# Modulated transformer block: gated recurrent mixer, output projection, convolutional gated MLP

A Trainium2 kernel in Tile, and a series of changes to it. Each change is traced through the code, then its result is given.

The kernel streams the projection weights through `wf` tiles, splits them into high and low `F32R` halves in `wh` and `wl`, and sums three matmuls per 128-row chunk in a PSUM bank. `run` walks the list of entries and, before each chunk, calls `split_to` for the weights ahead and `step` for at least one turn of every live generator. Those generators carry the normalizations, the recurrences, the gates and the second modulation, which `mod2_all` spreads over the projection steps by a credit counter. Tile orders the engines from the accesses, and a tag with `bufs` slots hands a slot on once all accessors of its earlier tile are done. After the output projection the code drains the generators, forms the residual and the second norm, and runs the up and down projections.

## The inputs

The reference program's inputs, by name, type and shape:

~~~text
x: float32 [1, 256, 2048]
c: float32 [1, 2048]
ctx: float32 [1, 256, 2048]
c_ctx: float32 [2048]
w_mod: float32 [1, 2048, 12288]
b_mod: float32 [1, 12288]
norm_g: float32 [1, 4, 2048]
w_in: float32 [1, 2048, 7168]
hg_lower_bounds: float32 [1, 2, 1024]
hg_norm_g: float32 [1, 1024]
rg_conv_w: float32 [1, 4, 1024]
rg_conv_b: float32 [1, 1024]
rg_wa: float32 [1, 2, 8, 128, 128]
rg_ba: float32 [1, 2, 1024]
rg_wx: float32 [1, 2, 8, 128, 128]
rg_bx: float32 [1, 2, 1024]
rg_lambda: float32 [1, 2, 1024]
w_out: float32 [1, 2048, 2048]
ffn_w_up: float32 [1, 2048, 11264]
ffn_conv_w: float32 [1, 3, 11264]
ffn_conv_b: float32 [1, 11264]
ffn_w_down: float32 [1, 5632, 2048]
~~~

## The kernel

This version passes the check below. Parts that the changes do not touch are left out, as marked.

~~~python
from contextlib import ExitStack
import numpy as np
import concourse.bass as bass
import concourse.tile as tile
from concourse import mybir
from concourse._compat import with_exitstack
F32 = mybir.dt.float32
F32R = mybir.dt.float32r
U8 = mybir.dt.uint8
AF = mybir.ActivationFunctionType
OP = mybir.AluOpType
PSUM = bass.MemoryType.PSUM
D = 2048
KC = D // 128
T = 256
NH = 8
DFF = 11 * D // 4
NJ = DFF // 128
GW = 64
GR = T // GW
EPS = 1e-6
_SM = {}
# ... lines 23 to 27 left out
SMALL = _off
EARLY = [("rx", 0), ("rx", 1), ("rx", 2), ("zf", 0), ("zb", 0), ("v", 0)]
ORDER = [("q", 0), ("zf", 1), ("zb", 1), ("rx", 3), ("v", 1), ("q", 1),
# ... lines 31 to 37 left out
BASE = {"q": 0, "zf": 8, "zb": 16, "v": 24, "g": 32, "rx": 40, "rg": 48}
# ... lines 39 to 57 left out
):
# ... lines 59 to 61 left out
    def sub(t, off, dims):
        return bass.AP(tensor=t.tensor, offset=t.offset + off, ap=[list(t.ap[0])] + dims)
    cp = ctx.enter_context(tc.tile_pool(name="cp", bufs=1))
    wp = ctx.enter_context(tc.tile_pool(name="wp", bufs=1))
    mp = ctx.enter_context(tc.tile_pool(name="mp", bufs=2))
    psm = ctx.enter_context(tc.tile_pool(name="psm", bufs=3, space=PSUM))
    psl = ctx.enter_context(tc.tile_pool(name="psl", bufs=2, space=PSUM))
    pss = ctx.enter_context(tc.tile_pool(name="pss", bufs=1, space=PSUM))
    psx = ctx.enter_context(tc.tile_pool(name="psx", bufs=1, space=PSUM))
    def mbank():
        return psm.tile([128, 512], F32, name="mb", tag="mb")
    def lbank():
        return psl.tile([128, 512], F32, name="lv", tag="lv")
    turn = {"s": 0}
    def sbank(which=None):
        if which is None:
            which = turn["s"] = 1 - turn["s"]
        return pss.tile([128, 512], F32, name="sd", tag=f"sd{which}")
    def xbank():
        return psx.tile([128, 512], F32, name="xb", tag="xb")
    sm = cp.tile([128, SMALL], F32, name="sm")
    nc.sync.dma_start(sm, small)
    def P(name, k=0, n=1):
        o = _SM[name] + k
        return sm[:, o:o + n]
    ident = cp.tile([128, 128], F32, name="ident")
    masks = cp.tile([128, 7, 128], U8, name="masks")
    sel = cp.tile([4, 2], F32, name="sel")
    ones = cp.tile([128, 1], F32, name="ones")
    dve.memset(ones, 1.0)
    entries = []
    gens = []
    halves = []
    fetched, ring = {}, {}
    state = {"next": 0, "split": 0, "fetch": 0}
    H = 1024
    LATER = object()
    BACK = ("rg_all", "mod2_all", "mod2_sum", "norms", "mix_gen", "transposes", "gate2", "second_norm", "gate_rows",
            "first_norm")
    RING = 3
    DEPTH = 4
    LEAD = 2
    def add_entry(**e):
        e["half0"] = len(halves)
        e["nh"] = e.get("nh", 2)
        halves.extend((len(entries), h) for h in range(e["nh"]))
        entries.append(e)
    def fetch(upto=None):
        while state["fetch"] < (upto or len(entries)):
            j = state["fetch"]
            if j >= RING:
                e = entries[j - RING]
                if state["next"] <= j - RING if e["nh"] == 0 else state["split"] < e["half0"] + e["nh"]:
                    return
            fetched[j] = wp.tile([128, D], F32, name="wf", tag="wf", bufs=RING)
            n = entries[j]["nh"] * H or D
            nc.sync.dma_start(fetched[j][:, :n], entries[j]["src"])
            state["fetch"] += 1
    def split_to(k, lo=dve):
        while state["split"] <= min(k, len(halves) - 1):
            j, h = halves[state["split"]]
            if j not in fetched or (entries[state["next"]]["nh"] == 0 and j > state["next"] + 1):
                return
            wh = wp.tile([128, H], F32R, name="wh", tag="wh", bufs=DEPTH)
            wl = wp.tile([128, H], F32R, name="wl", tag="wl", bufs=DEPTH)
            w = fetched[j][:, h * H:(h + 1) * H]
            if entries[j].get("hi") == "dve":
                dve.tensor_copy(wh, w)
            else:
                act.activation(wh, w, AF.Copy)
            lo.tensor_tensor(wl, w, wh.bitcast(F32), op=OP.subtract)
            ring[state["split"]] = (wh, wl)
            state["split"] += 1
            fetch()
    def step(which=None):
        later = []
        for g in which or list(gens):
            try:
                if next(g) is LATER:
                    later.append(g)
            except StopIteration:
                gens.remove(g)
        for g in later:
            try:
                next(g)
            except StopIteration:
                gens.remove(g)
    def alive(*names):
        return [g for g in gens if g.__name__ in names]
    def drain():
        while gens:
            step()
    def run(upto):
        while state["next"] < upto:
            i = state["next"]
            e = entries[i]
            for name in e.get("after", ()):
                while alive(name):
                    step(alive(name))
            for c in range(e["nt"]):
                split_to(e["half0"] + c * e["nh"] // e["nt"] + LEAD)
                if "pre" in e:
                    e["pre"](c)
                step()
                e["mm"](c, (lambda h: ring[e["half0"] + h]) if e["nh"] else fetched[i])
            if e.get("done"):
                e["done"]()
            state["next"] += 1
            fetch()
    def run_group(n):
        i = state["next"]
        ps = [entries[i + b]["view"]() for b in range(n)]
        for kc in range(KC):
            for b in range(n):
                k = entries[i + b]["half0"]
                entries[i + b]["mmk"](ps[b], kc, lambda h: ring[k + h], kc)
        for b in range(n):
            entries[i + b]["done"]()
        state["next"] += n
    def tasks_after(gen):
        gens.insert(sum(g.__name__ not in BACK for g in gens), gen)
    def add_s1(src, h, n, after, view=None, hi="act", order=range(KC)):
        box = {}
        nt = n // 128
        per = KC // nt
        def start():
            box["ps"] = mbank()[:, :n] if view is None else view()
            return box["ps"]
        def mmk(ps, kc, get, i):
            wh, wl = get(kc // 8)
            w = slice(kc % 8 * 128, (kc % 8 + 1) * 128)
            hh, hl = h["hh"][:, kc, :n], h["hl"][:, kc, :n]
            pe.matmul(ps, wh[:, w], hh, start=(i == 0), stop=False)
            pe.matmul(ps, wh[:, w], hl, start=False, stop=False)
            pe.matmul(ps, wl[:, w], hh, start=False, stop=(i == KC - 1))
        def mm(c, get):
            if c == 0:
                start()
            for i in range(c * per, (c + 1) * per):
                mmk(box["ps"], order[i], get, i)
        def done():
            g = after(box["ps"])
            if g is not None:
                tasks_after(g)
        add_entry(src=src, nt=nt, mm=mm, mmk=mmk, view=start, done=done, hi=hi)
    pre = ExitStack()
    hp = tc.tile_pool(name="hp", bufs=1, side="right")
    hpool = hp.__enter__()
    h1 = {"hh": hpool.tile([128, KC, 512], F32R, name="hh"), "hl": hpool.tile([128, KC, 512], F32R, name="hl")}
    lp_ = tc.tile_pool(name="oyp", bufs=1)
    oyp = lp_.__enter__()
    oy = oyp.tile([128, KC, T], F32, name="oy")
    ot, yt = oy[:, :NH, :], oy[:, NH:, :]
    tp = pre.enter_context(tc.tile_pool(name="tp", bufs=1))
    xt = [oy.rearrange("p (k a) t -> p k (a t)", a=2), tp.tile([128, KC // 2, 512], F32, name="xt")]
    def xk(kc, n=1):
        h, k = divmod(kc, KC // 2)
        return xt[h][:, k:k + n, :] if n > 1 else xt[h][:, k, :]
    mod1 = {}
    def add_mod1(g, q, after, whole):
        rows = 2 if whole else 4
        def mm(c, get):
            if q == 0:
                mod1["ps"] = sbank(g // 4)
            ps = mod1["ps"][0:rows, :]
            for k in range(4):
                if whole:
                    pe.matmul(ps, cs[:, :, 4 * q + k], get[:, k * 512:(k + 1) * 512],
                              start=(q == 0 and k == 0), stop=(q == 3 and k == 3))
                    continue
                wh, wl = get(k // 2)
                cc = c4[:, 4 * q + k, :]
                s = slice(k % 2 * 512, (k % 2 + 1) * 512)
                pe.matmul(ps, cc, wh[:, s], start=(q == 0 and k == 0), stop=False)
                pe.matmul(ps, cc, wl[:, s], start=False, stop=(q == 3 and k == 3))
        def done():
            if q == 3:
                tasks_after(after(mod1["ps"], sel if rows == 4 else ident[0:2, 0:2]))
        add_entry(src=wmod[g, q], nt=1, nh=0 if whole else 2, mm=mm, done=done)
    s1 = cp.tile([128, 2, KC], F32, name="s1")
    sh1 = cp.tile([128, 2, KC], F32, name="sh1")
    def mod1_sums(ps, sel):
        n = sel.shape[0]
        sb = tp.tile([4, 512], F32, name="msb", tag="msb", bufs=2)[0:n, :]
        act.activation(sb, ps[0:n, :], AF.Copy)
        yield
        if n == 4:
            yield
        for j in range(4):
            pe.matmul(ps[:, 2 * j:2 * j + 2], sb[:, j * 128:(j + 1) * 128], sel, start=True, stop=True)
        yield
        return ps[:, 0:8].rearrange("p (j w) -> p w j", w=2)
    def mod1_shift(g):
        def gen(ps, sel):
            v = yield from mod1_sums(ps, sel)
            b = P("bm", 4 * g, 4)[:, None, :].to_broadcast([128, 2, 4])
            dve.tensor_tensor(sh1[:, :, 4 * g:4 * g + 4], v, b, op=OP.add)
        return gen
    def mod1_scale(g):
        def h1_gen(ps, sel):
# ... lines 262 to 271 left out
            for kc in range(4 * g, 4 * g + 4):
                f = tp.tile([128, 512], F32, name="hf", tag="hf", bufs=2)
# ... lines 274 to 285 left out
    def add_early(g, third):
        def mm(c, get):
            wh, wl = get(0)
            b = 2 * third + c
            if g == 0:
                early[b] = (mbank, mbank, mbank, lbank, lbank, xbank)[b]()
            for k in range(4):
                kc = 4 * g + k
                w = slice(c * 512 + k * 128, c * 512 + (k + 1) * 128)
                pe.matmul(early[b], wh[:, w], h1["hh"][:, kc, :], start=(kc == 0), stop=False)
                pe.matmul(early[b], wh[:, w], h1["hl"][:, kc, :], start=False, stop=False)
                pe.matmul(early[b], wl[:, w], h1["hh"][:, kc, :], start=False, stop=(kc == KC - 1))
        def done():
            if g == 3:
                for b in range(2 * third, 2 * third + 2):
                    name, i = EARLY[b]
                    tasks_after(rx_raw(i, early[b]) if name == "rx" else raw(name, early[b]))
        add_entry(src=wearly[g, third], nt=2, nh=1, mm=mm, done=done, after=("h1_gen",))
    due = iter((15, 17, 19, 23, 25, 27, 29, 31, 32, 32, 32, 32))
    todo = [(g, third) for g in range(4) for third in range(3)]
    n = next(due)
    for i in range(32):
        g, q = divmod(i, 4)
        g, kind = divmod(g, 2)
        add_mod1(4 * kind + g, q, (mod1_shift, mod1_scale)[kind](g), i < 16)
        while todo and n == i + 1:
            add_early(*todo.pop(0))
            n = next(due, None)
    n_start = len(entries)
    afters = {
        "rx": lambda b, ps: rx_raw(b, ps), "rg": lambda b, ps: rgate_gen(b, ps), "zf": lambda h, ps: z_gen(h, 0, ps),
        "zb": lambda h, ps: z_gen(h, 1, ps), "v": lambda h, ps: v_gen(h, ps), "q": lambda h, ps: q_gen(h, ps),
        "g": lambda h, ps: g_gen(h, ps)}
    for i, (name, b) in enumerate(ORDER):
        add_s1(win[i], h1, 512 if name in ("rx", "zf", "zb", "v") else 256,
               lambda ps, name=name, b=b: afters[name](b, ps), hi="dve" if name == "rg" else "act")
    n_close = len(entries) - 2
    n_g = len(entries)
    mix = {}
    last = [0, 1, 2, 3, 4, 5, 8, 9, 10, 11, 12, 13, 14, 15, 6, 7]
    for n in range(KC):
        add_s1(wout[n], mix, 256, lambda ps, n=n: out_gen(n, ps), order=last if n == 0 else range(KC))
    n_out = len(entries)
    h2 = {}
    upbox = {}
    def up_view(j, half):
        def f():
            upbox[j, half] = (mbank, lbank)[half]()[:, :T + 2]
            return upbox[j, half]
        return f
    for j in range(NJ):
        add_s1(wup[j], h2, T + 2, lambda ps: None, view=up_view(j, 0))
        add_s1(wup[NJ + j], h2, T + 2, lambda ps, j=j: up_gen(j), view=up_view(j, 1))
    n_up = len(entries)
    dn = {}
    def down_mm(half, kc, tb, wh, wl, ns=(0, 1)):
        ah, al = dn[half * NJ + kc]
        t = slice(tb * 128, (tb + 1) * 128)
        for a, w, first, last in ((ah, wh, True, False), (ah, wl, False, False), (al, wh, False, True)):
            for n in ns:
                s = slice(n * 512, (n + 1) * 512)
                pe.matmul(dn["ps" + str(half)][tb * 2 + n], a[:, t], w[:, s],
                          start=(kc == 0 and first), stop=(kc == NJ - 1 and last))
    def add_down(half, u):
        def mm(c, get):
            kc = 2 * u + c
            if u == 0 and c == 0:
                dn["ps" + str(half)] = [lbank(), lbank(), sbank(), sbank()] if half == 0 else \
                    [xbank(), mbank(), mbank(), mbank()]
            last = u >= NJ // 2 - 2 and half == 1
            if not last:
                for tb in range(2):
                    down_mm(half, kc, tb, *get(c))
                dn.pop(half * NJ + kc)
            elif u == NJ // 2 - 2:
                dn["w", c] = get(c)
            else:
                for ns in (((0, 1),), ((0,), (1,)))[c]:
                    for k in range(4):
                        down_mm(half, NJ - 4 + k, c, *(dn["w", k] if k < 2 else get(k - 2)), ns)
                    for n in ns:
                        final(c, n)
        def pre(c):
            k = half * NJ + 2 * u + c + 2
            if k < 2 * NJ:
                act_split(k)
        def done():
            if u == NJ // 2 - 1:
                if half == 0:
                    tasks_after(down_gen())
# ... lines 376 to 381 left out
    def load_x(q):
        nc.sync.dma_start(xk(4 * q, 4), xs[:, 4 * q:4 * q + 4, :])
    load_x(0)
    nc.sync.dma_start(ident, ident_d)
    mf32 = tp.tile([128, 7 * 128], F32, name="mf32")
    cs = cp.tile([128, 2, KC], F32, name="cs")
    c4 = cp.tile([128, KC, 4], F32R, name="c4")
    sg = tp.tile([128, 32], F32, name="csg")
# ... lines 390 to 395 left out
    lb = cp.tile([128, 2 * NH], F32, name="lb")
    oml = cp.tile([128, 2 * NH], F32, name="oml")
    sp4, sp8 = P("c", 0, 16), P("c", 16, 16)
    def gate_consts():
        ss_ = tp.tile([128, 16], F32, name="lbs")
        se = tp.tile([128, 16], F32, name="lbe")
        sr = tp.tile([128, 16], F32, name="lbr")
        la = tp.tile([128, 16], F32, name="la")
        lu = tp.tile([128, 16], F32, name="lu")
        lz = tp.tile([128, 16], F32, name="lz")
        lp = tp.tile([128, 16], F32, name="lp")
# ... lines 407 to 433 left out
    dummy = cp.tile([128, 1], F32, name="dummy")
    def sqrt_table():
        act.activation(dummy, ones, AF.Sqrt)
    def rsqrt(dst, src, scale, t1, t2):
        dve.tensor_scalar(t1, src, scale, EPS, op0=OP.mult, op1=OP.add)
        act.activation(t2, t1, AF.Sqrt)
        dve.reciprocal(dst, t2)
        dve.tensor_tensor(t2, dst, dst, op=OP.mult)
        dve.scalar_tensor_tensor(t2, t2, -0.5, t1, op0=OP.mult, op1=OP.mult)
        dve.scalar_tensor_tensor(dst, t2, 1.5, dst, op0=OP.add, op1=OP.mult)
    rq = cp.tile([128, 3, 16], F32, name="rq")
    def token_sums(sqs, nb, bank=sbank):
        ps = bank()
        for b in range(nb):
            for i, sq in enumerate(sqs):
                pe.matmul(ps[:, b:b + 1], sq[:, b * 128:(b + 1) * 128], ones,
                          start=(i == 0), stop=(i == len(sqs) - 1))
        return ps[:, :nb]
    def spread(cols, nb, bank=sbank):
        ps = bank()
        for b in range(nb):
            pe.matmul(ps[:, b * 128:(b + 1) * 128], cols[:, b:b + 1].to_broadcast([128, 128]), ident,
                      start=True, stop=True)
        return ps[:, :nb * 128]
    xdone = []
    def first_norm():
        qs = tp.tile([128, 2, 512], F32, name="qs0")
        for q in range(4):
            if q < 3:
                load_x(q + 1)
            for i in range(4 * q, 4 * q + 4, 2):
                sq = tp.tile([128, 2, 512], F32, name="sq", tag="sq", bufs=2)
# ... lines 466 to 482 left out
        rb0 = tp.tile([128, 512], F32, name="rb0")
# ... lines 484 to 490 left out
    def raw(name, ps):
        o = {"zf": 0, "zb": 512, "v": 1024}[name]
        act.activation(oyf[:, o:o + 512], ps, AF.Copy)
        raws[name] = oyf[:, o:o + 512]
        return
        yield
    fdone = set()
    def rx_raw(b, ps):
        if b < 7:
            o = {0: 8, 1: 6, 2: 14, 3: 12, 4: 6, 5: 14, 6: 6}[b] * T
            t = oyf[:, o:o + 512]
        else:
            while NH - 1 not in fdone:
                yield
            t = hq.tile([128, 2, 512], F32, name="f", tag="f", bufs=1)[:, 0, :]
        act.activation(raster(t[:, :T]), colmaj(ps[:, :T]), AF.Copy)
        act.activation(t[:, T:], ps[:, T:], AF.Copy)
        rgsrc[b] = t
    def raster(t):
        return t.rearrange("p (r w) -> p w r", r=GR)
    def colmaj(t):
        return t.rearrange("p (w r) -> p w r", r=GR)
    run(n_start)
    while alive("gen", "h1_gen", "raw", "rx_raw"):
        step()
    pool.tensor_copy(masks.rearrange("p l t -> p (l t)"), mf32)
    pre.close()
    gg1 = cp.tile([128, KC], F32, name="gg1")
    s2 = cp.tile([128, KC], F32, name="s2")
    sh2 = cp.tile([128, KC], F32, name="sh2")
    mod2 = {}
    def mod2_fetch(u):
        g, kc = divmod(u, KC)
        if 8 + g < 24 and u not in mod2:
            mod2[u] = mp.tile([128, 512], F32, name="wm", tag="wm", bufs=5)
            nc.sync.dma_start(mod2[u], wmod[8 + g, kc // 4][:, (kc % 4) * 512:(kc % 4 + 1) * 512])
    def mod2_acc(g, acc):
        for kc in range(KC):
            u = KC * g + kc
            for ahead in range(5):
                mod2_fetch(u + ahead)
            w = mod2.pop(u)
            cc = cs[:, 0, kc:kc + 1]
            if kc == 0:
                dve.tensor_scalar(acc, w, cc, None, op0=OP.mult)
            else:
                dve.scalar_tensor_tensor(acc, w, cc, acc, op0=OP.mult, op1=OP.add)
            yield
    def mod2_gen():
        for g in range(12):
            acc = mp.tile([128, 512], F32, name="macc", tag="macc", bufs=2)
            yield from mod2_acc(g, acc)
            gens.append(mod2_sum(g, acc))
    def mod2_sum(g, acc):
        yield
        yield
        yield
        ps = xbank()
        for j in range(4):
            pe.matmul(ps[:, j:j + 1], acc[:, j * 128:(j + 1) * 128], ones, start=True, stop=True)
        v = rq[:, 2, 8 + g % 2 * 4:12 + g % 2 * 4]
        act.activation(v, ps[:, 0:4], AF.Copy)
        yield
        kind, k0 = divmod(g, 4)
        k0 *= 4
        d = (gg1, sh2, s2)[kind][:, k0:k0 + 4]
        dve.tensor_tensor(d, v, P("bm", 32 + 4 * g, 4), op=OP.add)
        if kind == 0:
            dve.tensor_tensor(d, d, P("g", 16 + k0, 4), op=OP.mult)
        if kind == 2:
            dve.scalar_tensor_tensor(d, d, 1.0, P("g", 32 + k0, 4), op0=OP.add, op1=OP.mult)
    def mod2_all():
        g = mod2_gen()
        due = 0.0
        while True:
            i = state["next"]
            due += 1.1 if i < n_start + 12 else 1.3 if i < n_g - NH else 0.3 if i < n_g else 1.0
            while due >= 1:
                due -= 1
                try:
                    next(g)
                except StopIteration:
                    return
            yield
    ssq = cp.tile([128, 2 * NH], F32, name="ssq")
    hp2_cm = tc.tile_pool(name="hp2", bufs=1, side="right")
    hq = hp2_cm.__enter__()
    pc = hq.tile([128, 2, T], F32, name="pc")
    pool.memset(pc, 1.0)
    wgs = {}
    def wg_fetch(b):
        if b < NH:
            wgs[b] = hq.tile([128, 4, 128], F32, name="wg", tag="wg")
            nc.sync.dma_start(wgs[b], wgate[b])
    ydone = set()
    def rg_all():
        for b in range(NH):
            while b not in rgsrc:
                yield
            yield from rg_chain(b, rgsrc[b].rearrange("p (a t) -> p a t", a=2))
            ydone.add(b)
    def rg_chain(b, x):
        xh, xl, wh, wl = (hq.tile([128, 512], F32R, name=n, tag=n) for n in ("xh", "xl", "gh", "gl"))
        wg = wgs[b].rearrange("p a n -> p (a n)")
        act.activation(wh, wg, AF.Copy)
        pool.tensor_tensor(wl, wg, wh.bitcast(F32), op=OP.subtract)
        wg_fetch(b + 1)
        xc = hq.tile([128, 2, T], F32, name="xc", tag="xc")
# ... lines 599 to 609 left out
        for d in range(2):
            k = 8 * d + b
            r, iv, th, t = (hq.tile([128, 512], F32, name=n, tag=n) for n in ("r", "iv", "th", "t"))
# ... lines 613 to 641 left out
    def rgate_gen(b, ps):
        while b not in ydone:
            yield
        gl = cp.tile([128, T], F32, name="gl", tag="gl", bufs=1)
        act.activation(raster(gl), colmaj(ps), AF.Gelu_apprx_tanh)
        yield
        pool.tensor_tensor(yt[:, b, :], yt[:, b, :], gl, op=OP.mult)
# ... lines 649 to 652 left out
    def z_gen(h, d, ps):
        if d == 0:
            hd[h] = {"f": hq.tile([128, 2, 512], F32, name="f", tag="f", bufs=1) if h else
                     oyf[:, :1024].rearrange("p (a t) -> p a t", a=2),
                     "k": hq.tile([128, 2, 512], F32, name="k", tag="k", bufs=2)}
        f, k = hd[h]["f"], hd[h]["k"]
        act.activation(k[:, d, :], ps, AF.Sigmoid, scale=-1.0)
        act.activation(f[:, d, :], ps, AF.Sigmoid)
        yield
        o, l = oml[:, 8 * d + h:8 * d + h + 1], lb[:, 8 * d + h:8 * d + h + 1]
        dve.tensor_scalar(f[:, d, :], f[:, d, :], o, l, op0=OP.mult, op1=OP.add)
        dve.tensor_scalar(k[:, d, :], k[:, d, :], o, None, op0=OP.mult)
    def v_gen(h, ps):
        if h:
            vt = hq.tile([128, 512], F32, name="vt", tag="vt")
# ... lines 668 to 674 left out
        v = hq.tile([128, 4, 128], F32, name="v", tag="v", bufs=2)
# ... lines 676 to 680 left out
    def q_gen(h, ps):
        while h and h - 1 in hd:
            yield
        q = hq.tile([128, T], F32, name="q", tag="q")
        act.activation(q, ps, AF.Sigmoid)
        yield
        dve.tensor_tensor(q, q, ps, op=OP.mult)
        yield from tree(h, q)
    def tree(h, q):
        f, k, v = hd[h]["f"], hd[h]["k"], hd[h]["v"]
        qa = hq.tile([128, 2, T], F32, name="qa", tag="qa")
        ks = hq.tile([128, T], F32, name="ks", tag="kc", bufs=3)
        ad = hq.tile([128, 2, 128], F32, name="ad", tag="ad")
# ... lines 694 to 707 left out
        def join(i):
            dve.copy_predicated(ad, masks[:, i:i + 1, :].to_broadcast([128, 2, 128]), levs.pop(i))
        levs = {}
        for i in range(10):
# ... lines 712 to 729 left out
            if i < 7:
                kv = sub(k, 0, [[2 * hh, n], [512 + hh, 2], [1, hh]])
                qv = sub(qa, hh, [[2 * hh, n], [T - hh, 2], [1, hh]])
                kc[i] = hq.tile([128, T], F32, name="kc", tag="kc", bufs=3)
                qc[i] = hq.tile([128, T], F32, name="qc", tag="qc", bufs=3)
# ... lines 735 to 741 left out
                tn = hq.tile([128, 2, n], F32, name=f"tn{i}", tag=f"tn{i % 2}")
# ... lines 743 to 778 left out
    def head_norm(h0, n):
        s = slice(2 * h0, 2 * (h0 + n))
        rsqrt(rso[:, s], ssq[:, s], 1.0 / 128, rq[:, 0, s], rq[:, 1, s])
    rso = cp.tile([128, 2 * NH], F32, name="rso")
    def g_gen(h, ps):
        sg = cp.tile([128, T], F32, name="gl", tag="gl", bufs=1)
        act.activation(sg, ps, AF.Silu)
        while h not in normed:
            yield
        dve.scalar_tensor_tensor(ot[:, h, :], ot[:, h, :], P("hg", h), sg, op0=OP.mult, op1=OP.mult)
        pb = spread(rso[:, 2 * h:2 * h + 2], 2)
        dve.tensor_tensor(ot[:, h, :], ot[:, h, :], pb, op=OP.mult)
    normed, hdone = set(), set()
    def norms():
        while NH - 2 not in hdone:
            yield
        yield
        head_norm(0, NH - 1)
        normed.update(range(NH - 1))
        while NH - 1 not in hdone:
            yield
        yield
        head_norm(NH - 1, 1)
        normed.add(NH - 1)
# ... lines 803 to 807 left out
    mix_cm = tc.tile_pool(name="mixp", bufs=1)
    mixp = mix_cm.__enter__()
    mix["hh"] = mixp.tile([128, KC, T], F32R, name="mh")
    mix["hl"] = mixp.tile([128, KC, T], F32R, name="ml")
    def mix_split(k):
        a, b = (raster, colmaj) if k < NH else ((lambda x: x), (lambda x: x))
        hi, lo, v = a(mix["hh"][:, k, :]), a(mix["hl"][:, k, :]), b(oy[:, k, :])
        act.activation(hi, v, AF.Copy)
        (pool if k % 3 == 1 else dve).tensor_tensor(lo, v, hi.bitcast(F32), op=OP.subtract)
    def mix_gen():
        for k in (0, 1, 2, 3, 4, 5, 8, 9, 10, 11, 12, 13, 14, 15):
            mix_split(k)
            if k % 4 == 3:
                yield
    gens.append(mix_gen())
    run(n_g)
    while alive("g_gen", "mix_gen"):
        step()
    mix_split(6)
    mix_split(7)
    hp.__exit__(None, None, None)
    def transposes():
        for tb in range(2):
            for q in range(4):
                pt = sbank()
                for j in range(4):
                    pe.transpose(pt[:, j * 128:(j + 1) * 128], x1[:, 4 * q + j, tb * 128:(tb + 1) * 128], ident)
                act.activation(x1t[:, tb, q * 512:(q + 1) * 512], pt, AF.Copy)
                yield
    def act_split(k):
        kc = k % NJ
        ah, al = (ap_.tile([128, T], F32R, name=n, tag=n, bufs=4) for n in ("ah", "al"))
        act.activation(ah, actt[:, kc, :], AF.Copy)
        dve.tensor_tensor(al, actt[:, kc, :], ah.bitcast(F32), op=OP.subtract)
        dn[k] = (ah, al)
    def up_gen(j):
        while not normed2:
            yield
        t = upp.tile([128, 2, T], F32, name="ut", tag="ut", bufs=2)
        u = mp.tile([128, 512], F32, name="macc", tag="macc", bufs=2).rearrange("p (w t) -> p w t", w=2)
        b = upp.tile([128, 2, 2], F32, name="ub", tag="ub", bufs=2)
        for w in range(2):
            ch = w * NJ + j
            p = upbox.pop((j, w))
            dve.tensor_tensor(u[:, w, :], p[:, :T], rb2, op=OP.mult)
            dve.tensor_scalar(b[:, w, 0:1], p[:, T:T + 1], -1.0, None, op0=OP.mult)
            dve.scalar_tensor_tensor(b[:, w, 1:2], b[:, w, 0:1], fws[:, ch:ch + 1], P("fb", ch), op0=OP.mult, op1=OP.add)
            act.activation(t[:, w, :], u[:, w, :], AF.Identity, bias=b[:, w, 1:2], scale=P("fw", 2 * NJ + ch))
        yield
        for w in range(2):
            ch = w * NJ + j
            dve.scalar_tensor_tensor(t[:, w, 1:], u[:, w, :T - 1], P("fw", ch), t[:, w, 1:], op0=OP.mult, op1=OP.add)
            dve.scalar_tensor_tensor(t[:, w, :T - 1], u[:, w, 1:], P("fw", 4 * NJ + ch), t[:, w, :T - 1],
                                     op0=OP.mult, op1=OP.add)
            e = t[:, w, 0::T - 1]
            w02 = sub(sm, _SM["fw"] + ch, [[4 * NJ, 2]])
            dve.scalar_tensor_tensor(e, w02, b[:, w, 0:1], e, op0=OP.mult, op1=OP.add)
        yield
        act.activation(t[:, 0, :], t[:, 0, :], AF.Gelu_apprx_tanh)
        pool.tensor_tensor(actt[:, j, :], t[:, 0, :], t[:, 1, :], op=OP.mult)
    xq = ctx.enter_context(tc.tile_pool(name="xq", bufs=1, side="right"))
    h2_cm = tc.tile_pool(name="h2p", bufs=1, side="right")
    h2p = h2_cm.__enter__()
    x1 = xq.tile([128, KC, T], F32, name="x1")
    nc.sync.dma_start(x1, xr)
    op_cm = tc.tile_pool(name="op", bufs=1, side="right")
    opp = op_cm.__enter__()
    mg = oy
    sacc = opp.tile([128, T], F32, name="sacc")
    sqs = {}
    def out_gen(n, ps):
        sqs[n] = opp.tile([128, T], F32, name="sqm", tag="sqm", bufs=2) if n else sacc
        act.activation(sqs[n], ps, AF.Square)
        if 0 < n < KC - 1:
            pool.tensor_tensor(sacc, sacc, sqs[n], op=OP.add)
        if n < KC - 1:
            act.activation(mg[:, n, :], ps, AF.Identity, scale=gg1[:, n:n + 1])
        else:
            sqs["last"] = ps
        return
        yield
    run(n_out - 1)
    fws = masks.rearrange("p l t -> p (l t)").bitcast(F32)[:, :2 * NJ]
    pool.tensor_tensor(fws, P("fw", 0, 2 * NJ), P("fw", 2 * NJ, 2 * NJ), op=OP.add)
    pool.tensor_tensor(fws, fws, P("fw", 4 * NJ, 2 * NJ), op=OP.add)
    pool.tensor_scalar(fws, fws, -1.0, None, op0=OP.mult)
    h2["hh"] = h2p.tile([128, KC, T + 2], F32R, name="h2h")
    h2["hl"] = h2p.tile([128, KC, T + 2], F32R, name="h2l")
    v = sh2[:, :, None].to_broadcast([128, KC, 2])
    act.activation(h2["hh"][:, :, T:], v, AF.Copy)
    dve.tensor_tensor(h2["hl"][:, :, T:], v, h2["hh"][:, :, T:].bitcast(F32), op=OP.subtract)
    run(n_out)
    split_to(entries[n_out + 2]["half0"] - 2)
    sqrt_table()
    drain()
    rb = opp.tile([128, T], F32, name="rb2")
    c = rq[:, :, 0:2]
    rsqrt(c[:, 0, :], token_sums([sacc, sqs[KC - 1]], 2), 1.0 / D, c[:, 1, :], c[:, 2, :])
    pb = spread(c[:, 0, :], 2)
    def residual(eng, ks, r=rb):
        s = slice(ks[0], ks[-1] + 1)
        eng.tensor_tensor(mg[:, s, :], mg[:, s, :], r[:, None, :].to_broadcast([128, len(ks), T]), op=OP.mult)
        eng.tensor_tensor(x1[:, s, :], x1[:, s, :], mg[:, s, :], op=OP.add)
    def scaled(ks):
        for n in ks:
            act.activation(h2["hh"][:, n, :T], x1[:, n, :], AF.Identity, scale=s2[:, n:n + 1])
            dve.scalar_tensor_tensor(h2["hl"][:, n, :T], x1[:, n, :], s2[:, n:n + 1],
                                     h2["hh"][:, n, :T].bitcast(F32), op0=OP.mult, op1=OP.subtract)
    residual(dve, range(0, 1), pb)
    act.activation(rb, pb, AF.Copy)
    residual(pool, range(10, 13))
    residual(dve, range(1, 2))
    scaled(range(0, 1))
    act.activation(mg[:, KC - 1, :], sqs["last"], AF.Identity, scale=gg1[:, KC - 1:])
    residual(dve, range(2, 3))
    scaled(range(1, 2))
    residual(dve, range(3, 5))
    scaled(range(2, 3))
    split_to(entries[n_out + 2]["half0"] - 1, lo=pool)
    residual(pool, range(13, 16))
    residual(dve, range(5, 7))
    scaled(range(3, 5))
    residual(dve, range(7, 10))
    scaled(range(5, 16))
    for ks in (range(0, 4), range(4, 8), range(8, 12), range(12, 16)):
        s = slice(ks[0], ks[-1] + 1)
        act.activation(mg[:, s, :], x1[:, s, :], AF.Square)
        if ks[0]:
            pool.tensor_tensor(mg[:, 0:4, :], mg[:, 0:4, :], mg[:, s, :], op=OP.add)
        if ks[0] == 4:
            split_to(entries[n_out + 2]["half0"] + 0)
    qs = mp.tile([128, 512], F32, name="macc", tag="macc", bufs=2)
    pool.tensor_tensor(qs, mg[:, 0:2, :].rearrange("p k t -> p (k t)"), mg[:, 2:4, :].rearrange("p k t -> p (k t)"),
                       op=OP.add)
    normed2 = []
    def second_norm():
        yield
        yield
        yield
        c = rq[:, :, 2:4]
        rsqrt(c[:, 0, :], token_sums([qs[:, :T], qs[:, T:]], 2), 1.0 / D, c[:, 1, :], c[:, 2, :])
        yield
        act.activation(rb2, spread(c[:, 0, :], 2), AF.Copy)
        normed2.append(1)
    gens.append(second_norm())
    run_group(2)
    rb2 = cp.tile([128, T], F32, name="gl", tag="gl", bufs=1)
    op_cm.__exit__(None, None, None)
    mix_cm.__exit__(None, None, None)
    lp_.__exit__(None, None, None)
    ap_ = ctx.enter_context(tc.tile_pool(name="ap", bufs=1, reuse_waits="tile"))
    x1t = ap_.tile([128, 2, D], F32, name="x1t")
    actt = ap_.tile([128, NJ, T], F32, name="actt")
    x1f = x1.rearrange("p k t -> p (k t)")
    gacc = x1f[:, :D]
    up_cm = tc.tile_pool(name="upp", bufs=1, reuse_waits="tile")
    upp = up_cm.__enter__()
    run(n_out + 4)
    gens.append(transposes())
    run(n_out + 12)
    def gate2():
        due = 0.0
        for g in range(4):
            for _ in mod2_acc(12 + g, gacc[:, g * 512:(g + 1) * 512]):
                due += 2.0
                while due >= 1:
                    due -= 1
                    yield
    gens.append(gate2())
    run(n_up - 2)
    act_split(0)
    act_split(1)
    run(n_up)
    drain()
    up_cm.__exit__(None, None, None)
    h2_cm.__exit__(None, None, None)
    dp = ctx.enter_context(tc.tile_pool(name="dp", bufs=1, reuse_waits="tile"))
    gt = dp.tile([128, D], F32, name="gt")
    yg = dp.tile([128, 2, D], F32, name="yg")
    gr = yg[:, 1, :]
    st, base = rso[:, 0:8], rso[:, 8:10]
    def gate_rows():
        nc.sync.dma_start(gt, rows[0:1, :].to_broadcast([128, D]))
        nc.sync.dma_start(gr, rows[1:2, :].to_broadcast([128, D]))
        yield
        for n in range(4):
            s = slice(n * 512, (n + 1) * 512)
            ps = mbank()
            pe.matmul(ps, ones.to_broadcast([128, 128]), gacc[:, s], start=True, stop=True)
            dve.tensor_tensor(gt[:, s], ps, gt[:, s], op=OP.add)
            dve.scalar_tensor_tensor(gt[:, s], gt[:, s], -0.5, gr[:, s], op0=OP.mult, op1=OP.mult)
            yield
    def square(half, tb, n):
        sq = dp.tile([128, 512], F32, name="sqd", tag="sqd", bufs=2)
        k = tb * 4 + half * 2 + n
        act.activation(sq, dn["ps" + str(half)][tb * 2 + n], AF.Square, accum_out=st[:, k:k + 1])
    def gated(half, tb, n):
        s = slice(half * 1024 + n * 512, half * 1024 + (n + 1) * 512)
        dve.tensor_tensor(yg[:, tb, s], dn["ps" + str(half)][tb * 2 + n], gt[:, s], op=OP.mult)
    def down_gen():
        for i in range(4):
            gated(0, *divmod(i, 2))
            yield
            square(0, *divmod(i, 2))
        yield
        for tb in range(2):
            a = base[:, tb:tb + 1]
            dve.tensor_scalar(a, st[:, 4 * tb:4 * tb + 1], 1.0 / D, EPS, op0=OP.mult, op1=OP.add)
            dve.scalar_tensor_tensor(a, st[:, 4 * tb + 1:4 * tb + 2], 1.0 / D, a, op0=OP.mult, op1=OP.add)
# ... lines 1017 to 1046 left out
def _cols(a):
    a = np.asarray(a)
    return a.reshape(-1, 128).T
def _blocks(w):
    k, n = w.shape
    return w.reshape(k // 128, 128, n // 128, 128).transpose(2, 1, 0, 3).reshape(n // 128, 128, k)
# ... lines 1053 to 1079 left out
_INS = ["small", "xs", "xr", "rows", "wmod", "wearly", "win", "wout", "wup", "wdn", "wgate", "ident", "masks", "sel"]
def kernel(**inputs):
# ... lines 1082 to 1088 left out
    for name in _INS:
        a = np.ascontiguousarray(laid[name])
        arrays[f"in_{name}_dram"] = a
        args.append(nc.dram_tensor(f"in_{name}_dram", a.shape, _mybir.dt.from_np(a.dtype), kind="ExternalInput").ap())
    args.append(nc.dram_tensor("out_0_dram", (T, D), _mybir.dt.float32, kind="ExternalOutput").ap())
# ... lines 1094 to 1098 left out
~~~

## The check

Each version is built for the chip and then run in the instruction-level simulator with its race detector on. The run must end, and the outputs must be finite and agree with the reference within bounds. A version can fail by a data race (a PSUM bank conflict among them), a semaphore race, a deadlock, NaN or inf, wrong values, a read of memory that it has not written, or a refusal by the build. The simulator fills memory that was never written with NaN and refuses most reads of bytes that still belong to an earlier tile. Tile gives a tile its slot at its first write; tiles of one tag take their slots in the order in which the code first writes them, while other ready work may be reordered; a deadlock over slots is found when the kernel is built.

## Change 1, to the kernel above

~~~diff
--- before.py
+++ after.py
@@ -519,28 +519,43 @@
     s2 = cp.tile([128, KC], F32, name="s2")
     sh2 = cp.tile([128, KC], F32, name="sh2")
     mod2 = {}
-    def mod2_fetch(u):
-        g, kc = divmod(u, KC)
-        if 8 + g < 24 and u not in mod2:
-            mod2[u] = mp.tile([128, 512], F32, name="wm", tag="wm", bufs=5)
-            nc.sync.dma_start(mod2[u], wmod[8 + g, kc // 4][:, (kc % 4) * 512:(kc % 4 + 1) * 512])
+    summed = set()
+    units = [(2 * p + d, kc) for p in range(6) for kc in range(KC) for d in range(2)]
+    units += [(g, kc) for g in range(12, 16) for kc in range(KC)]
+    def mod2_fetch(i):
+        if i < len(units) and i not in mod2:
+            g, kc = units[i]
+            mod2[i] = mp.tile([128, 512], F32, name="wm", tag="wm", bufs=4)
+            nc.sync.dma_start(mod2[i], wmod[8 + g, kc // 4][:, (kc % 4) * 512:(kc % 4 + 1) * 512])
+    def mod2_unit(i, acc, shared):
+        kc = units[i][1]
+        for ahead in range(4):
+            mod2_fetch(i + ahead)
+        w = mod2.pop(i)
+        cc = cs[:, 0, kc:kc + 1]
+        if shared and kc:
+            act.activation(w, w, AF.Copy, scale=cc)
+            pool.tensor_tensor(acc, acc, w, op=OP.add)
+        elif shared:
+            pool.tensor_scalar(acc, w, cc, None, op0=OP.mult)
+        elif kc == 0:
+            dve.tensor_scalar(acc, w, cc, None, op0=OP.mult)
+        else:
+            dve.scalar_tensor_tensor(acc, w, cc, acc, op0=OP.mult, op1=OP.add)
     def mod2_acc(g, acc):
         for kc in range(KC):
-            u = KC * g + kc
-            for ahead in range(5):
-                mod2_fetch(u + ahead)
-            w = mod2.pop(u)
-            cc = cs[:, 0, kc:kc + 1]
-            if kc == 0:
-                dve.tensor_scalar(acc, w, cc, None, op0=OP.mult)
-            else:
-                dve.scalar_tensor_tensor(acc, w, cc, acc, op0=OP.mult, op1=OP.add)
+            mod2_unit(KC * g + kc, acc, False)
             yield
     def mod2_gen():
-        for g in range(12):
-            acc = mp.tile([128, 512], F32, name="macc", tag="macc", bufs=2)
-            yield from mod2_acc(g, acc)
-            gens.append(mod2_sum(g, acc))
+        for p in range(6):
+            acc = [mp.tile([128, 512], F32, name="macc", tag="macc", bufs=3) for _ in range(2)]
+            for j in range(2 * KC):
+                mod2_unit(2 * KC * p + j, acc[j % 2], j % 2)
+                yield
+            for d in range(2):
+                gens.append(mod2_sum(2 * p + d, acc[d]))
+            while 2 * p + 1 not in summed:
+                yield
     def mod2_sum(g, acc):
         yield
         yield
@@ -548,6 +563,7 @@
         ps = xbank()
         for j in range(4):
             pe.matmul(ps[:, j:j + 1], acc[:, j * 128:(j + 1) * 128], ones, start=True, stop=True)
+        summed.add(g)
         v = rq[:, 2, 8 + g % 2 * 4:12 + g % 2 * 4]
         act.activation(v, ps[:, 0:4], AF.Copy)
         yield
@@ -844,7 +860,7 @@
         while not normed2:
             yield
         t = upp.tile([128, 2, T], F32, name="ut", tag="ut", bufs=2)
-        u = mp.tile([128, 512], F32, name="macc", tag="macc", bufs=2).rearrange("p (w t) -> p w t", w=2)
+        u = mp.tile([128, 512], F32, name="macc", tag="macc", bufs=3).rearrange("p (w t) -> p w t", w=2)
         b = upp.tile([128, 2, 2], F32, name="ub", tag="ub", bufs=2)
         for w in range(2):
             ch = w * NJ + j
@@ -936,7 +952,7 @@
             pool.tensor_tensor(mg[:, 0:4, :], mg[:, 0:4, :], mg[:, s, :], op=OP.add)
         if ks[0] == 4:
             split_to(entries[n_out + 2]["half0"] + 0)
-    qs = mp.tile([128, 512], F32, name="macc", tag="macc", bufs=2)
+    qs = mp.tile([128, 512], F32, name="macc", tag="macc", bufs=3)
     pool.tensor_tensor(qs, mg[:, 0:2, :].rearrange("p k t -> p (k t)"), mg[:, 2:4, :].rearrange("p k t -> p (k t)"),
                        op=OP.add)
     normed2 = []
~~~

The change runs the first twelve `mod2` column groups in pairs, one accumulated on `dve` and one through `act` and `pool`, with three `macc` slots, four `wm` slots and a wait on `summed`. Two things are to be checked: whether `gg1` and `sh2` are completely written before their first readers at the pace of `mod2_all`, and whether every reused `macc` slot has its earlier readers issued first.

`BASE` numbers seven kinds of eight blocks and `EARLY` takes six, so 50 entries lie between `n_start` and `n_g`: 26 of four chunks and 24 of two, 152 steps. The last eight entries take at most 32, leaving 120 steps at 1.1 or more, 132 credits. A pair spends 32 credits and its wait at most eight, because the sums issue their matmuls in the fourth step after being appended. `gg1` needs two pairs, 73 credits and five steps, and `out_gen` reads it past `n_g`. `sh2` needs 153; nine more credits at 0.3 and 30 output chunks at 1.0 make 171 before `v = sh2[:, :, None]`. Both are complete.

`summed.add(g)` follows the four matmuls on `acc`, and sum `2 * p + 1` is stepped second, so both sums have issued when the loop ends. The next pair takes the third `macc` slot and one whose readers are all issued. `second_norm` reads `qs` before `normed2` lets `up_gen` write `u`. Every reused slot has its readers ahead.

Verdict: it passes the check.

Result: the version passed the check.

## Change 2, on top of change 1

~~~diff
--- before.py
+++ after.py
@@ -519,7 +519,6 @@
     s2 = cp.tile([128, KC], F32, name="s2")
     sh2 = cp.tile([128, KC], F32, name="sh2")
     mod2 = {}
-    summed = set()
     units = [(2 * p + d, kc) for p in range(6) for kc in range(KC) for d in range(2)]
     units += [(g, kc) for g in range(12, 16) for kc in range(KC)]
     def mod2_fetch(i):
@@ -554,8 +553,6 @@
                 yield
             for d in range(2):
                 gens.append(mod2_sum(2 * p + d, acc[d]))
-            while 2 * p + 1 not in summed:
-                yield
     def mod2_sum(g, acc):
         yield
         yield
@@ -563,7 +560,6 @@
         ps = xbank()
         for j in range(4):
             pe.matmul(ps[:, j:j + 1], acc[:, j * 128:(j + 1) * 128], ones, start=True, stop=True)
-        summed.add(g)
         v = rq[:, 2, 8 + g % 2 * 4:12 + g % 2 * 4]
         act.activation(v, ps[:, 0:4], AF.Copy)
         yield
~~~

The change removes the `summed` set and the loop in `mod2_gen` that waits on it, so the next pair of groups starts without that wait. Two things are to be checked: whether the `mod2_sum` matmuls reading a pair's `macc` tiles are issued before the next pair's first write needs their slots, and whether `gg1` and `sh2` are completely written before their first readers.

Pair 0 fills two `macc` tiles in units 0 to 31. The next credit appends both `mod2_sum` generators and, in the same resume, writes pair 1's first tile through `dve`. One credit later `pool.tensor_scalar(acc, w, cc, None, op0=OP.mult)` first writes the second. The sums yield three times and issue their matmuls in the fourth step after being appended, so this fourth tile meets `bufs=3` full, with pair 0 unread.

Pool's instructions keep their written order here, under `tc.manual_schedule()`, and Pool stops there. The `wm` tiles of units 33, 35 and 37 end in Pool and stay, so at most one of four slots still turns and the `wm` DMAs on `nc.sync` soon stop. Pair 0's matmuls stand on `pe` behind other matmuls, fed in part through Pool, where `rg_chain` splits `xl`. The write waits for the sums, and the sums for work behind the write.

`gg1` and `sh2` need 64 and 128 units, in time by code order, but the build deadlocks over `macc` first.

Verdict: it deadlocks.

Result: the version deadlocked.

~~~text
DeadlockException: Deadlock detected!
Tile macc_2181 (needed by I-2238, InstTensorScalarPtr from kernel.py::539) is waiting for a slot of tag 'macc' (without tag= or offset=, a tile's tag is its name) of pool 'mp' (bufs=3); all of that tag's slots are held by macc_1186, macc_1187, macc_2180.
Tile wm_2317 (needed by I-2318, InstDMACopy from kernel.py::528) is waiting for a slot of tag 'wm' (without tag= or offset=, a tile's tag is its name) of pool 'mp' (bufs=4); all of that tag's slots are held by wm_2128, wm_2182, wm_2259, wm_2285.
If the tiles on a line above must be live at the same time, raise bufs= for their tag or give some of them another tag.
  line 1106, in kernel: with _tile.TileContext(nc) as tc:
~~~

## Change 3, on top of change 1

~~~diff
--- before.py
+++ after.py
@@ -519,7 +519,6 @@
     s2 = cp.tile([128, KC], F32, name="s2")
     sh2 = cp.tile([128, KC], F32, name="sh2")
     mod2 = {}
-    summed = set()
     units = [(2 * p + d, kc) for p in range(6) for kc in range(KC) for d in range(2)]
     units += [(g, kc) for g in range(12, 16) for kc in range(KC)]
     def mod2_fetch(i):
@@ -554,8 +553,6 @@
                 yield
             for d in range(2):
                 gens.append(mod2_sum(2 * p + d, acc[d]))
-            while 2 * p + 1 not in summed:
-                yield
     def mod2_sum(g, acc):
         yield
         yield
@@ -563,7 +560,6 @@
         ps = xbank()
         for j in range(4):
             pe.matmul(ps[:, j:j + 1], acc[:, j * 128:(j + 1) * 128], ones, start=True, stop=True)
-        summed.add(g)
         v = rq[:, 2, 8 + g % 2 * 4:12 + g % 2 * 4]
         act.activation(v, ps[:, 0:4], AF.Copy)
         yield
@@ -580,7 +576,7 @@
         due = 0.0
         while True:
             i = state["next"]
-            due += 1.1 if i < n_start + 12 else 1.3 if i < n_g - NH else 0.3 if i < n_g else 1.0
+            due += 1.3 if i < n_start + 12 else 1.5 if i < n_g - NH else 0.3 if i < n_g else 1.0
             while due >= 1:
                 due -= 1
                 try:
~~~

The change removes the `summed` wait from `mod2_gen` and raises the first two pacing rates in `mod2_all` to 1.3 and 1.5. Two things are to be checked: whether `gg1` and `sh2` are completely written before `out_gen` and the `h2` tail read them, and whether the `mod2_sum` matmuls on a pair's `macc` tiles precede the next pair's writes that need those slots.

`gg1` comes from groups 0 to 3, 64 units, and `sh2` from groups 4 to 7, 64 more. `BASE` and `EARLY` leave 50 entries and 152 steps before `n_g`, at least 120 of them at 1.3 or 1.5, which is 156 credits. `out_gen` and the `h2` tail read past `n_g`, so in code order both tiles are complete.

After unit 31 one resume appends both sums and writes pair 1's first `macc` tile; the next credit has `pool.tensor_scalar` write the second. The sums reach their matmuls four steps on, after five or more further units. Three slots therefore hold pair 0's two unread tiles and pair 1's first when the fourth is due.

Pool, whose instructions keep their written order here under `tc.manual_schedule()`, halts at that write. The `wm` tiles of units 33, 35 and 37 wait with it, so at most one of four slots still turns and the `wm` DMAs on `nc.sync` soon halt. The sum matmuls stand on `pe` behind steps that Pool feeds. The faster pace does not shorten the three yields, and the circle closes as a deadlock.

Verdict: it deadlocks.

Result: the version deadlocked.

~~~text
DeadlockException: Deadlock detected!
Tile macc_2046 (needed by I-2083, InstTensorScalarPtr from kernel.py::539) is waiting for a slot of tag 'macc' (without tag= or offset=, a tile's tag is its name) of pool 'mp' (bufs=3); all of that tag's slots are held by macc_1186, macc_1187, macc_2045.
Tile wm_2113 (needed by I-2114, InstDMACopy from kernel.py::528) is waiting for a slot of tag 'wm' (without tag= or offset=, a tile's tag is its name) of pool 'mp' (bufs=4); all of that tag's slots are held by wm_1968, wm_2047, wm_2081, wm_2084.
If the tiles on a line above must be live at the same time, raise bufs= for their tag or give some of them another tag.
  line 1106, in kernel: with _tile.TileContext(nc) as tc:
~~~

## Change 4, on top of change 1

~~~diff
--- before.py
+++ after.py
@@ -580,7 +580,7 @@
         due = 0.0
         while True:
             i = state["next"]
-            due += 1.1 if i < n_start + 12 else 1.3 if i < n_g - NH else 0.3 if i < n_g else 1.0
+            due += 1.3 if i < n_start + 12 else 1.5 if i < n_g - NH else 0.3 if i < n_g else 1.0
             while due >= 1:
                 due -= 1
                 try:
~~~

The change raises the first two pacing rates in `mod2_all` to 1.3 and 1.5 and keeps the `summed` wait in `mod2_gen`. Two things are to be checked: whether the `summed` wait still places each pair's `mod2_sum` matmuls before the next writes to their `macc` slots, and whether `gg1` and `sh2` are completely written before their first readers, counting the steps spent waiting.

The loop `while 2 * p + 1 not in summed` tests a set, and `summed.add(g)` runs only after the four matmuls that read `acc`. Credits spent meanwhile resume the loop and yield again, issuing no unit. The two sums are appended in order and both reach their matmuls in the fourth later step, where `mod2_all` is stepped ahead of them, so pair `p + 1` starts in the fifth at the earliest. Its two first writes need two of three `macc` slots: one is free, the other's readers are issued. In `wm`, unit i prefetches unit i + 3 after the reads of unit i - 1, four tiles for four slots at any rate. The reuse holds.

Four waiting steps at 1.5 spend at most six credits, and the appending step at most two. `gg1` thus needs 32 + 8 + 32 + 1 = 73 credits and `sh2` 153, each plus five steps. Of the 152 steps before `n_g`, at least 120 run at 1.3 or more, 156 credits, and 15 output entries add 30. `out_gen` reads `gg1` past `n_g`, and `sh2` is read after `run(n_out - 1)`. Both are complete.

Verdict: it passes the check.

Result: the version passed the check.

## Change 5, to the kernel above

~~~diff
--- before.py
+++ after.py
@@ -330,13 +330,16 @@
     upbox = {}
     def up_view(j, half):
         def f():
-            upbox[j, half] = (mbank, lbank)[half]()[:, :T + 2]
+            upbox[j, half] = (mbank, xbank if j == 2 else lbank)[half]()[:, :T + 2]
             return upbox[j, half]
         return f
     for j in range(NJ):
         add_s1(wup[j], h2, T + 2, lambda ps: None, view=up_view(j, 0))
         add_s1(wup[NJ + j], h2, T + 2, lambda ps, j=j: up_gen(j), view=up_view(j, 1))
     n_up = len(entries)
+    for i, lead in enumerate(((3, 3), (3, 3), (4, 5), (6, 7))):
+        entries[n_out - 4 + i]["lead"] = lead
+    GROUP = 4
     dn = {}
     def down_mm(half, kc, tb, wh, wl, ns=(0, 1)):
         ah, al = dn[half * NJ + kc]
~~~

The change moves the second up-projection accumulator of `j == 2` from `lbank` to `xbank`, stores `lead` pairs on the last four output-projection entries and defines `GROUP`. Two things are to be checked: whether the single `xb` slot's readers, `up_gen(2)` included, are issued before its next tile is written, and whether `split_to` stays within the `DEPTH` slots of `wh` and `wl` with those entries.

`psx` has one `xb` slot. Its earlier tiles in the modulation are those of `mod2_sum`, each read by `act.activation(v, ps[:, 0:4], AF.Copy)`, and `drain()` empties `gens` before the up projection. Entry `n_out + 5` opens the tile for `j == 2`; 258 columns fit its 512-column bank, and its first matmul has `start`. `up_gen(2)` reads it through `upbox.pop((j, w))` with two `dve` operations. The next `xbank()` is in `add_down` with `half == 1`, behind `run(n_up)` and a second `drain()`. `gate2` issues no sum, and `transposes` and `second_norm` use `sbank`. The slot's readers are all ahead of its next write. `lv` loses one user, so its two slots serve one tile fewer.

`run` calls `split_to(e["half0"] + c * e["nh"] // e["nt"] + LEAD)` with `LEAD = 2`; it never reads `lead`, and nothing reads `GROUP`. For the last four output entries chunk c has halves c, c + 1 and c + 2 live, since the matmuls on half c - 1 are already issued. Three halves fit `DEPTH = 4` in `wh` and in `wl`.

Verdict: it passes the check.

Result: the version passed the check.

## Change 6, on top of change 5

~~~diff
--- before.py
+++ after.py
@@ -101,6 +101,7 @@
     RING = 3
     DEPTH = 4
     LEAD = 2
+    more = {"halves": ()}
     def add_entry(**e):
         e["half0"] = len(halves)
         e["nh"] = e.get("nh", 2)
@@ -168,15 +169,16 @@
                 e["done"]()
             state["next"] += 1
             fetch()
-    def run_group(n):
-        i = state["next"]
-        ps = [entries[i + b]["view"]() for b in range(n)]
+    def run_group(n, between):
+        es = entries[state["next"]:state["next"] + n]
+        ps = [e["view"]() for e in es]
         for kc in range(KC):
-            for b in range(n):
-                k = entries[i + b]["half0"]
-                entries[i + b]["mmk"](ps[b], kc, lambda h: ring[k + h], kc)
-        for b in range(n):
-            entries[i + b]["done"]()
+            between(kc)
+            for a, b in ((0, 0), (1, 0), (0, 1)):
+                for p, e in zip(ps, es):
+                    e["mmp"](p, kc, a, b, ring[e["half0"] + kc // 8][a], kc == 0 and a + b == 0, kc == KC - 1 and b == 1)
+        for e in es:
+            e["done"]()
         state["next"] += n
     def tasks_after(gen):
         gens.insert(sum(g.__name__ not in BACK for g in gens), gen)
@@ -194,6 +196,8 @@
             pe.matmul(ps, wh[:, w], hh, start=(i == 0), stop=False)
             pe.matmul(ps, wh[:, w], hl, start=False, stop=False)
             pe.matmul(ps, wl[:, w], hh, start=False, stop=(i == KC - 1))
+        def mmp(ps, kc, a, b, w, first, last):
+            pe.matmul(ps, w[:, kc % 8 * 128:(kc % 8 + 1) * 128], h[("hh", "hl")[b]][:, kc, :n], start=first, stop=last)
         def mm(c, get):
             if c == 0:
                 start()
@@ -203,7 +207,7 @@
             g = after(box["ps"])
             if g is not None:
                 tasks_after(g)
-        add_entry(src=src, nt=nt, mm=mm, mmk=mmk, view=start, done=done, hi=hi)
+        add_entry(src=src, nt=nt, mm=mm, mmp=mmp, view=start, done=done, hi=hi)
     pre = ExitStack()
     hp = tc.tile_pool(name="hp", bufs=1, side="right")
     hpool = hp.__enter__()
@@ -844,7 +848,7 @@
         dve.tensor_tensor(al, actt[:, kc, :], ah.bitcast(F32), op=OP.subtract)
         dn[k] = (ah, al)
     def up_gen(j):
-        while not normed2:
+        while not normed2 or j > 1 and j - 2 not in updone:
             yield
         t = upp.tile([128, 2, T], F32, name="ut", tag="ut", bufs=2)
         u = mp.tile([128, 512], F32, name="macc", tag="macc", bufs=2).rearrange("p (w t) -> p w t", w=2)
@@ -868,6 +872,7 @@
         yield
         act.activation(t[:, 0, :], t[:, 0, :], AF.Gelu_apprx_tanh)
         pool.tensor_tensor(actt[:, j, :], t[:, 0, :], t[:, 1, :], op=OP.mult)
+        updone.add(j)
     xq = ctx.enter_context(tc.tile_pool(name="xq", bufs=1, side="right"))
     h2_cm = tc.tile_pool(name="h2p", bufs=1, side="right")
     h2p = h2_cm.__enter__()
@@ -875,6 +880,8 @@
     nc.sync.dma_start(x1, xr)
     op_cm = tc.tile_pool(name="op", bufs=1, side="right")
     opp = op_cm.__enter__()
+    more["wp"] = opp
+    more["halves"] = [entries[n_out]["half0"] + i for i in (0, 1, 3, 5)]
     mg = oy
     sacc = opp.tile([128, T], F32, name="sacc")
     sqs = {}
@@ -900,10 +907,9 @@
     act.activation(h2["hh"][:, :, T:], v, AF.Copy)
     dve.tensor_tensor(h2["hl"][:, :, T:], v, h2["hh"][:, :, T:].bitcast(F32), op=OP.subtract)
     run(n_out)
-    split_to(entries[n_out + 2]["half0"] - 2)
     sqrt_table()
     drain()
-    rb = opp.tile([128, T], F32, name="rb2")
+    rb = sacc
     c = rq[:, :, 0:2]
     rsqrt(c[:, 0, :], token_sums([sacc, sqs[KC - 1]], 2), 1.0 / D, c[:, 1, :], c[:, 2, :])
     pb = spread(c[:, 0, :], 2)
@@ -918,42 +924,42 @@
                                      h2["hh"][:, n, :T].bitcast(F32), op0=OP.mult, op1=OP.subtract)
     residual(dve, range(0, 1), pb)
     act.activation(rb, pb, AF.Copy)
-    residual(pool, range(10, 13))
     residual(dve, range(1, 2))
-    scaled(range(0, 1))
+    scaled(range(0, 2))
     act.activation(mg[:, KC - 1, :], sqs["last"], AF.Identity, scale=gg1[:, KC - 1:])
-    residual(dve, range(2, 3))
-    scaled(range(1, 2))
-    residual(dve, range(3, 5))
-    scaled(range(2, 3))
-    split_to(entries[n_out + 2]["half0"] - 1, lo=pool)
-    residual(pool, range(13, 16))
-    residual(dve, range(5, 7))
-    scaled(range(3, 5))
-    residual(dve, range(7, 10))
-    scaled(range(5, 16))
-    for ks in (range(0, 4), range(4, 8), range(8, 12), range(12, 16)):
-        s = slice(ks[0], ks[-1] + 1)
-        act.activation(mg[:, s, :], x1[:, s, :], AF.Square)
-        if ks[0]:
-            pool.tensor_tensor(mg[:, 0:4, :], mg[:, 0:4, :], mg[:, s, :], op=OP.add)
-        if ks[0] == 4:
-            split_to(entries[n_out + 2]["half0"] + 0)
-    qs = mp.tile([128, 512], F32, name="macc", tag="macc", bufs=2)
-    pool.tensor_tensor(qs, mg[:, 0:2, :].rearrange("p k t -> p (k t)"), mg[:, 2:4, :].rearrange("p k t -> p (k t)"),
-                       op=OP.add)
-    normed2 = []
+    residual(dve, range(2, 4))
+    residual(dve, range(4, 6))
+    scaled(range(2, 6))
+    split_to(entries[n_out + GROUP]["half0"] - 1)
+    residual(dve, range(6, 9))
+    scaled(range(6, 9))
+    def between(kc):
+        if kc == 2:
+            residual(dve, range(9, 12))
+            scaled(range(9, 12))
+        if kc == 5:
+            residual(dve, range(12, 16))
+            scaled(range(12, 16))
+        if kc in (8, 10):
+            split_to(entries[n_out + GROUP]["half0"] + (kc - 8) // 2)
+        if kc >= 12:
+            s = slice(4 * (kc - 12), 4 * (kc - 11))
+            act.activation(mg[:, s, :], x1[:, s, :], AF.Square)
+            if kc > 12:
+                dve.tensor_tensor(mg[:, 0:4, :], mg[:, 0:4, :], mg[:, s, :], op=OP.add)
+    normed2, updone = [], set()
     def second_norm():
-        yield
-        yield
         yield
         c = rq[:, :, 2:4]
         rsqrt(c[:, 0, :], token_sums([qs[:, :T], qs[:, T:]], 2), 1.0 / D, c[:, 1, :], c[:, 2, :])
         yield
         act.activation(rb2, spread(c[:, 0, :], 2), AF.Copy)
         normed2.append(1)
+    run_group(GROUP, between)
+    qs = mp.tile([128, 512], F32, name="macc", tag="macc", bufs=2)
+    dve.tensor_tensor(qs, mg[:, 0:2, :].rearrange("p k t -> p (k t)"), mg[:, 2:4, :].rearrange("p k t -> p (k t)"),
+                      op=OP.add)
     gens.append(second_norm())
-    run_group(2)
     rb2 = cp.tile([128, T], F32, name="gl", tag="gl", bufs=1)
     op_cm.__exit__(None, None, None)
     mix_cm.__exit__(None, None, None)
@@ -965,7 +971,7 @@
     gacc = x1f[:, :D]
     up_cm = tc.tile_pool(name="upp", bufs=1, reuse_waits="tile")
     upp = up_cm.__enter__()
-    run(n_out + 4)
+    run(n_out + 6)
     gens.append(transposes())
     run(n_out + 12)
     def gate2():
~~~

The change interleaves four up-projection entries in `run_group`, moves part of the residual, scaling and squaring work into `between`, and gates `up_gen` on `updone`. Two things are to be checked: whether every `h2` chunk is written before the `mmp` matmuls that read it, and whether every `wh` and `wl` half the group needs can get a slot before the matmuls that release earlier halves.

Before the group the code calls `scaled` on chunks 0 to 1, 2 to 5 and 6 to 8; `between(2)` adds 9 to 11 and `between(5)` 12 to 15, each after the `residual` of the same chunks. `mmp` at step `kc` reads chunk `kc` only. In code order each chunk is written before it is read.

Call the group's first half X. `split_to(entries[n_out + GROUP]["half0"] - 1)` splits through X+7 before `run_group`. `split_to` takes every half from `wp` with `bufs=DEPTH`, four; it does not read `more`. X to X+3 fill `wh`, so X+4's `act.activation(wh, w, AF.Copy)` waits for X, which eight steps of entry 0 must finish reading. At `kc == 0` the third matmul already reads X+4, and `tc.manual_schedule()` keeps the matmuls on `pe` in written order here, so `kc == 1` stands behind it. `scaled(range(6, 9))`, needed for steps 6 and 7, is also coded behind that split.

X+4 waits for X, X for entry 0's later steps, those for X+4. Entry `n_out + 2` keeps its `wf` slot unread, so the fetch of entry `n_out + 5` stops too: a deadlock.

Verdict: it deadlocks.

Result: the version deadlocked.

~~~text
DeadlockException: Deadlock detected!
Tile wh_7672 (needed by I-7674, InstActivation from kernel.py::132) is waiting for a slot of tag 'wh' (without tag= or offset=, a tile's tag is its name) of pool 'wp' (bufs=4); all of that tag's slots are held by wh_7560, wh_7593, wh_7662, wh_7666.
Tile wf_7680 (needed by I-7681, InstDMACopy from kernel.py::119) is waiting for a slot of tag 'wf' (without tag= or offset=, a tile's tag is its name) of pool 'wp' (bufs=3); all of that tag's slots are held by wf_7527, wf_7597, wf_7670.
If the tiles on a line above must be live at the same time, raise bufs= for their tag or give some of them another tag.
  line 1103, in kernel: with _tile.TileContext(nc) as tc:
~~~
